# Two-layer trunk mixing windowed attention, gated delta rule and modulated SwiGLU

A Trainium2 kernel in Tile, and a series of changes to it. Each change is traced through the code, then its result is given.

For each of two layers the kernel normalises `x`, runs attention and a delta rule over 8 head steps, projects back, and then runs a SwiGLU block in 4 slices. `Weights` streams units through four `w` tiles on the Sync queue; Scalar and Vector split each unit into `wh` and `wl`, and `mm3` accumulates three products in PSUM. Generators held in `Steps` are advanced by `S.tick` between matmul groups, so head work is interleaved with the weight matmuls. Under `tc.manual_schedule()` each engine takes its instructions in the order in which the code emits them. Semaphores generated from tile accesses order the engines, and a tile gets its slot at its first write, in code order within its tag.

## The inputs

The reference program's inputs, by name, type and shape:

~~~text
x: float32 [1, 256, 2048]
c: float32 [1, 2048]
ln_mix: float32 [2, 2048]
ln_ffn: float32 [2, 2048]
w_ada: float32 [2, 2048, 12288]
b_ada: float32 [2, 12288]
w_in: float32 [2, 2048, 5392]
dn_conv_w: float32 [2, 4, 3072]
dn_a_log: float32 [2, 8]
dn_dt_bias: float32 [2, 8]
dn_norm_w: float32 [2, 128]
attn_sinks: float32 [2, 16]
w_out: float32 [2, 2048, 2048]
w_gate_up: float32 [2, 2048, 11264]
w_down: float32 [2, 5632, 2048]
ln_final: float32 [2048]
~~~

## The kernel

This version passes the check below.

~~~python
import numpy as np
import concourse.bass as bass
import concourse.tile as tile
from concourse import mybir
F32 = mybir.dt.float32
F32R = mybir.dt.float32r
AF = mybir.ActivationFunctionType
ALU = mybir.AluOpType
PSUM = bass.MemoryType.PSUM
D, T, L, H, NH, FT = 2048, 256, 2, 8, 16, 44
KT = D // 128
NF, NB = 11, 4
EPS = 1e-6
LEVELS = (1, 2, 4, 8, 16, 32, 64)
NEG = -1e30
class Cols:
    def __init__(self):
        self.n, self.at = 0, {}
    def add(self, name, n):
        self.at[name] = (self.n, n)
        self.n += n
CONST = Cols()
for _n, _w in (("ident", 128), ("triX", 256), ("ls", 128), ("amask", 256), ("ev", 1), ("cos", 256), ("sin", 256)):
    CONST.add(_n, _w)
for _b in LEVELS:
    CONST.add(f"m{_b}", 128 // _b)
PAR = Cols()
PAR.add("ln_final", 16)
for _l in range(L):
    for _n, _w in (("ln_mix", 16), ("ln_ffn", 16), ("conv", 96), ("norm_w", 1), ("sink", 16), ("a_log", 8), ("dt", 8)):
        PAR.add(f"{_n}{_l}", _w)
def constants():
    p = np.arange(128)[:, None]
    j = np.arange(128)[None, :]
    out = {"ident": p == j, "triX": np.concatenate([j >= p, np.ones((128, 128))], 1), "ls": p > j}
    own = np.where(j <= p, 0.0, NEG)
    out["amask"] = np.concatenate([np.where(j > p, 0.0, NEG), own], 1)
    out["ev"] = -1.0 * (p % 2 == 0)
    inv = 10000.0 ** (-np.arange(32, dtype=np.float32) * np.float32(2.0) / np.float32(64))
    ang = np.arange(T, dtype=np.float32)[None, :] * inv.astype(np.float32)[np.arange(128) % 32][:, None]
    out["cos"] = np.cos(ang.astype(np.float64))
    out["sin"] = np.sin(ang.astype(np.float64)) * np.where(p % 64 < 32, -1.0, 1.0)
    for b in LEVELS:
        n = np.arange(128 // b)[None, :] % (64 // b)
        out[f"m{b}"] = -1.0 * ((p // (2 * b) == n) & ((p // b) % 2 == 1))
    return np.concatenate([np.asarray(out[k], np.float32) for k in CONST.at], 1)
class Build:
    def __init__(self, tc, sb, ps):
        self.tc, self.nc, self.sb, self.ps = tc, tc.nc, sb, ps
        self.k = 0
    def t(self, tag, shape, dt=F32, bufs=None):
        self.k += 1
        return self.sb.tile(shape, dt, tag=tag, name=f"{tag}_{self.k}", bufs=bufs)
    def big(self):
        self.k += 1
        return self.ps.tile([128, 512], F32, tag="pm", name=f"pm_{self.k}", bufs=3)
    def small(self):
        self.k += 1
        return self.ps.tile([128, 512], F32, tag="psm", name=f"psm_{self.k}", bufs=5)
P_, V_ = "P", "V"
class Steps:
    def __init__(self):
        self.live = []
    def add(self, gen, phase=V_, wait=1):
        item = [gen, phase, wait]
        self.live.append(item)
        return item
    def run(self, phase):
        for item in list(self.live):
            if item[1] != phase:
                continue
            if item[2] > 0:
                item[2] -= 1
                continue
            try:
                r = next(item[0])
            except StopIteration:
                self.live.remove(item)
                continue
            item[1], item[2] = r if isinstance(r, tuple) else (r, 0)
    def tick(self, between=None):
        self.run(P_)
        if between:
            between()
        self.run(V_)
    def drain(self):
        while self.live:
            self.tick()
class Weights:
    AHEAD, SPLIT = 6, 2
    def __init__(self, b):
        self.b, self.units, self.got = b, [], {}
        self.loaded = self.used = 0
    def add(self, src, n):
        self.units.append((src, n))
    def tile(self, src):
        for u in range(2):
            self.add(src[:, u * 1024 : u * 1024 + 1024], 8)
    def quad(self, srcs):
        srcs = list(srcs)
        for u in range(2):
            for src in srcs:
                self.add(src[:, u * 1024 : u * 1024 + 1024], 8)
    def load(self, upto):
        b = self.b
        while self.loaded < min(upto, len(self.units)):
            src, n = self.units[self.loaded]
            w = b.t("w", [128, 1024], bufs=4)
            b.nc.sync.dma_start(out=w[:, : n * 128], in_=src)
            self.got[self.loaded] = [w, []]
            self.loaded += 1
    def split(self, u, part):
        if u >= len(self.units):
            return
        self.load(u + 1)
        b, n = self.b, self.units[u][1]
        w, parts = self.got[u]
        if len(parts) > part:
            return
        lo, hi = 4 * part, min(n, 4 * part + 4)
        if hi <= lo:
            return
        wh = b.t("wh", [128, 4, 128], F32R, bufs=8)
        wl = b.t("wl", [128, 4, 128], F32R, bufs=8)
        wv = w[:, lo * 128 : hi * 128].rearrange("p (k c) -> p k c", c=128)
        b.nc.scalar.copy(out=wh[:, : hi - lo, :], in_=wv)
        b.nc.vector.tensor_tensor(
            out=wl[:, : hi - lo, :], in0=wv, in1=wh[:, : hi - lo, :].bitcast(F32), op=ALU.subtract
        )
        parts.append((wh, wl))
    def pair(self, u, k):
        wh, wl = self.got[u][1][k // 4]
        return wh[:, k % 4, :], wl[:, k % 4, :]
def trunk(tc, xT, bada, crow, par, con, w_in, w_ba, w_ada, w_out, w_gu, w_dn, out):
    nc = tc.nc
    with (
        tc.tile_pool(name="sb", bufs=1) as sb,
        tc.tile_pool(name="ps", bufs=1, space=PSUM) as ps,
        tc.manual_schedule(),
    ):
        b = Build(tc, sb, ps)
        S = Steps()
        pr = b.t("par", [128, PAR.n])
        cn = b.t("con", [128, CONST.n])
        x = b.t("x", [128, KT, T])
        cs = b.t("cs", [128, D])
        mod = b.t("mod", [128, L, 96])
        nc.sync.dma_start(out=cs, in_=crow)
        nc.sync.dma_start(out=mod, in_=bada)
        nc.sync.dma_start(out=pr, in_=par)
        nc.sync.dma_start(out=x[:, 0:8, :], in_=xT[:, 0:8, :])
        nc.sync.dma_start(out=x[:, 8:16, :], in_=xT[:, 8:16, :])
        nc.sync.dma_start(out=cn, in_=con)
        def P(name, lo=0, hi=None):
            a, n = PAR.at[name]
            return pr[:, a + lo : a + (n if hi is None else hi)]
        def C(name):
            a, n = CONST.at[name]
            return cn[:, a : a + n]
        ident, triX, ls = C("ident"), C("triX"), C("ls")
        tri, ones = triX[:, 0:128], triX[:, 128:256]
        one = ones[:, 0:1]
        half_c = b.t("halfc", [128, 2, 2])
        nc.vector.memset(half_c[:, 0, :], 0.5)
        nc.vector.memset(half_c[:, 1, :], -0.5)
        W = Weights(b)
        for l in range(L):
            W.quad(w_in[l, i] for i in range(4))
            for i in range(4, 42):
                W.tile(w_in[l, i])
            for half in range(2):
                for c in range(KT):
                    W.add(w_out[l, half, c // 2][:, (c % 2) * 1024 : (c % 2) * 1024 + 1024], 8)
            W.quad(w_gu[l, f, g] for f in range(2) for g in range(2))
            for nb in range(NB):
                for f in range(2 if nb == 0 else 0, NF):
                    for g in range(2):
                        W.tile(w_gu[l, nb * NF + f, g])
                for k in range(KT):
                    W.add(w_dn[l, nb, k][:, 0:768], 6)
                    W.add(w_dn[l, nb, k][:, 768:1408], 5)
        per_layer = len(W.units) // L
        for i in range(4):
            cv = cs[:, i * 512 : i * 512 + 512]
            th = b.t("kq", [128, 512], bufs=2)
            nc.scalar.activation(out=th, in_=cv, func=AF.Tanh, scale=0.5)
            nc.vector.tensor_scalar(out=th, in0=th, scalar1=0.5, scalar2=0.5, op0=ALU.mult, op1=ALU.add)
            nc.vector.tensor_tensor(out=cv, in0=th, in1=cv, op=ALU.mult)
        class Ada:
            def __init__(self):
                self.todo = [
                    (l, m, k, i) for l in range(L) for m in (1, 0, 2, 4, 3, 5) for k in range(KT) for i in range(2)
                ]
                self.pos = {it: n for n, it in enumerate(self.todo)}
                self.nload = self.ndone = 0
                self.tiles = {}
                e = lambda l, u: l * per_layer + u - 8
                self.due = [
                    (64, 0), (160, e(0, 116)), (192, e(0, 160)), (304, e(1, 0)), (352, e(1, 116)), (384, e(1, 160))
                ]
            def want(self, u):
                lo_n, lo_u = self.due[0]
                for n, uu in self.due[1:]:
                    if u < uu:
                        return lo_n + int((n - lo_n) * (u - lo_u) / (uu - lo_u) + 0.999)
                    lo_n, lo_u = n, uu
                return lo_n
            def load(self, tag="wada", unit=0):
                l, m, k, i = self.todo[self.nload]
                w = b.t(tag, [128, 1024], bufs=4 if tag == "w" else 3)
                nc.sync.dma_start(out=w, in_=w_ada[l, m, k][:, i * 1024 : i * 1024 + 1024])
                self.tiles[self.nload] = (w, unit)
                self.nload += 1
            def compute(self, eng):
                l, m, k, i = self.todo[self.ndone]
                w, _ = self.tiles.pop(self.ndone)
                self.ndone += 1
                if i == 0:
                    self.part = b.t("n2", [128, 2], bufs=4)
                part = self.part
                ci, pi = cs[:, i * 1024 : i * 1024 + 1024], part[:, i : i + 1]
                if eng == "dve":
                    nc.vector.tensor_tensor_reduce(
                        out=w, in0=w, in1=ci, scale=1.0, scalar=0.0, op0=ALU.mult, op1=ALU.add, accum_out=pi
                    )
                else:
                    nc.gpsimd.tensor_tensor(out=w, in0=w, in1=ci, op=ALU.mult)
                    yield V_, 3
                    nc.scalar.activation(out=w, in_=w, func=AF.Copy, accum_out=pi)
                    yield V_, 1
                if i == 1:
                    at = m * 16 + k
                    nc.vector.scalar_tensor_tensor(
                        out=mod[:, l, at : at + 1], in0=part[:, 0:1], scalar=part[:, 1:2],
                        in1=mod[:, l, at : at + 1], op0=ALU.add, op1=ALU.add,
                    )
            def through(self, l, m):
                last = self.pos[l, m, KT - 1, 1]
                while self.ndone <= last:
                    if self.nload == self.ndone:
                        self.load()
                    for _ in self.compute("dve"):
                        pass
            def unit(self, u, t, ffn):
                if t == 0:
                    n = min(self.want(u + 3), len(self.todo))
                    while self.nload < n and self.nload - self.ndone < 3:
                        self.load(unit=u)
                elif t == 2 and self.nload > self.ndone and self.tiles[self.ndone][1] <= u - 2:
                    S.add(self.compute("dve" if ffn and (self.ndone // 2) % 2 else "pool"), wait=0)
        ada = Ada()
        phase = {"ffn": False}
        def M(l, m, lo=0, hi=16):
            return mod[:, l, m * 16 + lo : m * 16 + hi]
        def mm3(q, wp, a, first, last):
            wh, wl = wp
            nc.tensor.matmul(q, wh, a[:, 0, :], start=first, stop=False)
            nc.tensor.matmul(q, wh, a[:, 1, :], start=False, stop=False)
            nc.tensor.matmul(q, wl, a[:, 0, :], start=False, stop=last)
        def gemm(acts):
            q = b.big()[:, 0:T]
            n, done = len(acts), 0
            while done < n:
                u = W.used
                m = W.units[u][1]
                W.split(u, 0)
                W.split(u, 1)
                for t in range((m + 1) // 2):
                    ada.unit(u, t, phase["ffn"])
                    if t == 2:
                        W.load(u + W.AHEAD + 1)
                    S.tick((lambda: W.split(u + W.SPLIT, t // 2)) if t in (0, 2) else None)
                    for k in range(2 * t, min(m, 2 * t + 2)):
                        while acts[done + k] is None:
                            S.tick()
                        mm3(q, W.pair(u, k), acts[done + k], done + k == 0, done + k == n - 1)
                W.got.pop(u)
                W.used += 1
                done += m
            return q
        def gemm_quad(make):
            qs = [b.big() if i < 2 else b.small() for i in range(4)]
            u = W.used
            for k, a in enumerate(make()):
                for i in range(4):
                    v = u + 4 * (k // 8) + i
                    W.split(v, k % 8 // 4)
                    mm3(qs[i][:, 0:T], W.pair(v, k % 8), a, k == 0, k == KT - 1)
                    if k % 4 == 3 and k < KT - 1:
                        W.split(v + 4 * (k // 4 % 2), (k // 4 + 1) % 2)
                if k == 4:
                    W.load(u + 8)
                if k % 8 == 7:
                    for i in range(4):
                        W.got.pop(u + 4 * (k // 8) + i)
                if k > 8 and k % 2:
                    W.load(u + 8 + (k - 7) // 2)
            W.used += 8
            W.load(W.used + W.AHEAD)
            return [q[:, 0:T] for q in qs]
        def act_tile():
            return b.t("act", [128, 2, T], F32R, bufs=31)
        def split_act(src, outs, at):
            a = act_tile()
            nc.scalar.copy(out=a[:, 0, :], in_=src)
            yield V_
            nc.vector.tensor_tensor(out=a[:, 1, :], in0=src, in1=a[:, 0, :].bitcast(F32), op=ALU.subtract)
            outs[at] = a
        def power(out, in_, which):
            nc.gpsimd.tensor_tensor(out=out, in0=in_, in1=half_c[:, which, :], op=ALU.pow)
        sums = {}
        def square_in(key, k):
            sq = b.t("th", [128, T], bufs=2)
            nc.scalar.activation(out=sq, in_=x[:, k, :], func=AF.Square)
            yield V_
            if k == 0:
                sums[key] = b.t("sacc", [128, T], bufs=1)
                nc.vector.tensor_copy(out=sums[key], in_=sq)
            else:
                nc.vector.tensor_tensor(out=sums[key], in0=sums[key], in1=sq, op=ALU.add)
        def rms(key):
            s = sums[key]
            q = b.small()
            for tb in range(2):
                nc.tensor.matmul(q[:, tb : tb + 1], s[:, tb * 128 : (tb + 1) * 128], one, start=True, stop=True)
            m = b.t("n2", [128, 2], bufs=4)
            nc.vector.tensor_scalar(out=m, in0=q[:, 0:2], scalar1=1.0 / D, scalar2=EPS, op0=ALU.mult, op1=ALU.add)
            r = b.t("n2r", [128, 2], bufs=2)
            power(r, m, 1)
            dg = b.t("do", [128, 2, 128], bufs=2)
            nc.vector.tensor_tensor(
                out=dg, in0=ident.unsqueeze(1).to_broadcast([128, 2, 128]),
                in1=r.unsqueeze(2).to_broadcast([128, 2, 128]), op=ALU.mult,
            )
            q2 = b.small()
            nc.tensor.matmul(q2[:, 0:T], ones, dg.rearrange("p a c -> p (a c)"), start=True, stop=True)
            rb = b.t("ry", [128, T], bufs=2)
            nc.scalar.copy(out=rb, in_=q2[:, 0:T])
            return rb
        def normed(key, ln, l, sh, sc):
            S.drain()
            g = b.t("gain", [128, 16], bufs=2)
            nc.vector.scalar_tensor_tensor(out=g, in0=M(l, sc), scalar=1.0, in1=ln, op0=ALU.add, op1=ALU.mult)
            for v in (2, 3):
                W.split(W.used + v, 0)
            rb = rms(key)
            hs = []
            def make():
                ys = []
                def scaled(k):
                    y = b.t("cv", [128, T], bufs=4)
                    nc.vector.scalar_tensor_tensor(
                        out=y, in0=x[:, k, :], scalar=g[:, k : k + 1], in1=rb, op0=ALU.mult, op1=ALU.mult
                    )
                    ys.append(y)
                scaled(0)
                for k in range(KT):
                    if k < KT - 1:
                        scaled(k + 1)
                    a = act_tile()
                    s1 = M(l, sh, k, k + 1)
                    nc.scalar.activation(out=a[:, 0, :], in_=ys[k], func=AF.Identity, bias=s1)
                    nc.vector.scalar_tensor_tensor(
                        out=a[:, 1, :], in0=ys[k], scalar=s1, in1=a[:, 0, :].bitcast(F32), op0=ALU.add, op1=ALU.subtract
                    )
                    hs.append(a)
                    yield a
            return hs, make
        def add_x(q, gt, k, key=None):
            nc.vector.scalar_tensor_tensor(
                out=x[:, k, :], in0=q, scalar=gt[:, k : k + 1], in1=x[:, k, :], op0=ALU.mult, op1=ALU.add
            )
            if key:
                yield V_
                yield from square_in(key, k)
            if key == f"m{L}":
                yield V_
                nc.scalar.activation(out=x[:, k, :], in_=x[:, k, :], func=AF.Copy, scale=P("ln_final", k, k + 1))
        def betas(l, hs, ws, got):
            ba = b.t("ba", [128, 2, 16], bufs=1)
            for tb in range(2):
                yield P_
                q = b.small()
                for k in range(KT):
                    at = slice(tb * 128, (tb + 1) * 128)
                    nc.tensor.matmul(
                        q[:, 0:32], hs[k][:, 0, at], ws[:, k, :, :].rearrange("p a c -> p (a c)"), start=k == 0, stop=False
                    )
                    nc.tensor.matmul(q[:, 0:16], hs[k][:, 1, at], ws[:, k, 0, :], start=False, stop=k == KT - 1)
                yield V_
                lo = b.t("balo", [128, 16], bufs=1)
                nc.scalar.copy(out=lo, in_=q[:, 16:32])
                yield V_
                nc.vector.tensor_tensor(out=ba[:, tb, :], in0=q[:, 0:16], in1=lo, op=ALU.add)
            yield V_
            beta = b.t("beta", [128, 2, 8], bufs=2)
            nc.scalar.activation(out=beta, in_=ba[:, :, 0:8], func=AF.Tanh, scale=0.5)
            na = b.t("nega", [128, 8], bufs=1)
            nc.scalar.activation(out=na, in_=P(f"a_log{l}"), func=AF.Exp)
            v, u, s, s2, y = (b.t(n, [128, 2, 8], bufs=1) for n in ("sp_v", "sp_u", "sp_s", "sp_s2", "sp_y"))
            for tb in range(2):
                nc.vector.tensor_tensor(out=v[:, tb, :], in0=ba[:, tb, 8:16], in1=P(f"dt{l}"), op=ALU.add)
            nc.vector.scalar_tensor_tensor(out=u, in0=v, scalar=-1.0, in1=v, op0=ALU.mult, op1=ALU.max)
            yield V_
            nc.scalar.activation(out=u, in_=u, func=AF.Exp, scale=-1.0)
            nc.vector.tensor_scalar(out=beta, in0=beta, scalar1=0.5, scalar2=0.5, op0=ALU.mult, op1=ALU.add)
            nc.vector.tensor_scalar(out=na, in0=na, scalar1=-1.0, scalar2=None, op0=ALU.mult)
            yield V_
            nc.vector.tensor_scalar(out=s, in0=u, scalar1=2.0, scalar2=None, op0=ALU.add)
            nc.vector.reciprocal(out=s, in_=s)
            nc.vector.tensor_tensor(out=s, in0=s, in1=u, op=ALU.mult)
            nc.vector.tensor_tensor(out=s2, in0=s, in1=s, op=ALU.mult)
            nc.vector.tensor_scalar(out=y, in0=s2, scalar1=2.0 / 15, scalar2=2.0 / 13, op0=ALU.mult, op1=ALU.add)
            for n in (11, 9, 7, 5, 3, 1):
                nc.vector.tensor_tensor(out=y, in0=y, in1=s2, op=ALU.mult)
                nc.vector.tensor_scalar(out=y, in0=y, scalar1=2.0 / n, scalar2=None, op0=ALU.add)
                if n in (9, 5):
                    yield V_
            nc.vector.tensor_tensor(out=y, in0=y, in1=s, op=ALU.mult)
            g = b.t("g", [128, 2, 8], bufs=2)
            nc.vector.scalar_tensor_tensor(out=g, in0=v, scalar=0.0, in1=y, op0=ALU.max, op1=ALU.add)
            for tb in range(2):
                nc.vector.tensor_tensor(out=g[:, tb, :], in0=g[:, tb, :], in1=na, op=ALU.mult)
            got += [beta, g]
        def rope(q, res):
            xs = b.t("cv", [128, T], bufs=4)
            y = b.t("ry", [128, T], bufs=2)
            for i in range(4):
                nc.scalar.copy(out=xs[i * 32 : i * 32 + 32, :], in_=q[(i ^ 1) * 32 : (i ^ 1) * 32 + 32, :])
                if i == 1:
                    yield V_
            yield V_, 1
            nc.vector.tensor_tensor(out=y, in0=q, in1=C("cos"), op=ALU.mult)
            nc.gpsimd.tensor_tensor(out=xs, in0=xs, in1=C("sin"), op=ALU.mult)
            yield V_, 1
            nc.vector.tensor_tensor(out=y, in0=y, in1=xs, op=ALU.add)
            res.append(y)
        def kv_heads(l, qk, qv, got):
            vT = b.t("cv", [128, T], bufs=4)
            nc.scalar.copy(out=vT, in_=qv)
            res = []
            yield from rope(qk, res)
            k = res[0]
            yield P_
            v = b.t("av", [128, 2, 128], bufs=1)
            q = b.small()
            for tb in range(2):
                nc.tensor.transpose(q[:, tb * 128 : tb * 128 + 128], vT[:, tb * 128 : tb * 128 + 128], ident)
            yield V_
            kks = []
            for n in range(2):
                kk = b.t("ak", [128, T], bufs=2)
                for hh in range(2):
                    nc.scalar.copy(out=kk[hh * 64 : hh * 64 + 64, :], in_=k[n * 64 : n * 64 + 64, :])
                kks.append(kk)
            nc.vector.tensor_copy(out=v.rearrange("p a c -> p (a c)"), in_=q[:, 0:256])
            ns = b.t("nsink", [128, 16], bufs=2)
            nc.vector.tensor_scalar(out=ns, in0=P(f"sink{l}"), scalar1=-1.0, scalar2=None, op0=ALU.mult)
            got += kks + [v, ns]
        SPANS = ((0, 0, 128), (1, 128, 384))
        def attention(l, j, q, kv, outs):
            res = []
            yield from rope(q, res)
            while len(kv) < 4 or (j and outs[j - 1] is None):
                yield P_
            yield P_, 1
            q = res[0]
            kk, v, ns = kv[j // 4], kv[2], kv[3]
            vh = v[:, :, (j // 4) * 64 : (j // 4) * 64 + 64]
            rd = b.t("ard", [128, 2, 2], bufs=2)
            ss, sms = [b.small() for _ in range(2)], []
            for lo, hi, k0, k1 in ((0, 128, 0, 128), (128, 384, 0, 256)):
                for hh in range(2):
                    at = slice(hh * 64, hh * 64 + 64)
                    c0 = min(lo, 128)
                    nc.tensor.matmul(ss[hh][:, lo:hi], q[at, c0 : c0 + 128], kk[at, k0:k1], start=True, stop=True)
            for hh in range(2):
                yield V_
                h, s = 2 * j + hh, ss[hh]
                sm = b.t("w3", [128, 384], bufs=5)
                mx = b.t("amx", [128, 2], bufs=2)
                for tb, lo, hi in SPANS:
                    ma = C("amask")[:, 128:256] if tb == 0 else C("amask")
                    nc.vector.tensor_tensor_reduce(
                        out=sm[:, lo:hi], in0=s[:, lo:hi], in1=ma, scale=1.0, scalar=-3e38,
                        op0=ALU.add, op1=ALU.max, accum_out=mx[:, tb : tb + 1],
                    )
                nm = b.t("anm", [128, 2], bufs=2)
                nc.vector.tensor_scalar(
                    out=nm, in0=mx, scalar1=-0.125, scalar2=ns[:, h : h + 1], op0=ALU.mult, op1=ALU.min
                )
                sms.append((sm, nm))
            for hh in range(2):
                yield V_
                sm, nm = sms[hh]
                h = 2 * j + hh
                den = b.t("aden", [128, 2], bufs=2)
                es = b.t("aes", [128, 2], bufs=2)
                for tb, lo, hi in SPANS:
                    nc.scalar.activation(
                        out=sm[:, lo:hi], in_=sm[:, lo:hi], func=AF.Exp, bias=nm[:, tb : tb + 1], scale=0.125,
                        accum_out=den[:, tb : tb + 1],
                    )
                nc.scalar.activation(out=es, in_=nm, func=AF.Exp, bias=P(f"sink{l}", h, h + 1))
                sms[hh] = (sm, den, es)
            pts = []
            for hh in range(2):
                yield P_, 1
                sm, den, es = sms[hh]
                qt = b.small()
                for i in range(3):
                    nc.tensor.transpose(qt[:, i * 128 : i * 128 + 128], sm[:, i * 128 : i * 128 + 128], ident)
                yield V_
                nc.vector.tensor_tensor(out=den, in0=den, in1=es, op=ALU.add)
                nc.vector.reciprocal(out=rd[:, :, hh], in_=den)
                pt = b.t("w3", [128, 384], bufs=5)
                nc.scalar.copy(out=pt, in_=qt[:, 0:384])
                pts.append(pt)
            yield P_, 1
            pv = b.small()
            for hh in range(2):
                pt = pts[hh]
                o0, o1 = (pv[:, tb * 128 + hh * 64 : tb * 128 + hh * 64 + 64] for tb in range(2))
                nc.tensor.matmul(o0, pt[:, 0:128], vh[:, 0, :], start=True, stop=True)
                nc.tensor.matmul(o1, pt[:, 128:256], vh[:, 0, :], start=True, stop=False)
                nc.tensor.matmul(o1, pt[:, 256:384], vh[:, 1, :], start=False, stop=True)
            yield V_
            o = b.t("do", [128, 4, 64], bufs=2)
            nc.vector.tensor_tensor(
                out=o, in0=pv[:, 0:256].rearrange("p (a c) -> p a c", c=64),
                in1=rd.rearrange("p a c -> p (a c)").unsqueeze(2).to_broadcast([128, 4, 64]), op=ALU.mult,
            )
            yield P_, 1
            of = o.rearrange("p a c -> p (a c)")
            qo = b.small()
            for tb in range(2):
                nc.tensor.transpose(qo[:, tb * 128 : tb * 128 + 128], of[:, tb * 128 : tb * 128 + 128], ident)
            yield V_
            got = [None]
            yield from split_act(qo[:, 0:T], got, 0)
            outs[j] = got[0]
        def twice_silu(out, y):
            th = b.t("th", [128, T], bufs=2)
            nc.scalar.activation(out=th, in_=y, func=AF.Tanh, scale=0.5)
            yield V_
            nc.vector.scalar_tensor_tensor(out=out, in0=th, scalar=1.0, in1=y, op0=ALU.add, op1=ALU.mult)
        def conv_silu(l, out, q, ct, st, name):
            cw = P(f"conv{l}", ct * 4, ct * 4 + 4)
            y = b.t("cv", [128, T], bufs=4)
            nc.scalar.activation(out=y, in_=q, func=AF.Copy, scale=cw[:, 3:4])
            yield V_
            for d in (1, 2, 3):
                nc.vector.scalar_tensor_tensor(
                    out=y[:, d:], in0=q[:, : T - d], scalar=cw[:, 3 - d : 4 - d], in1=y[:, d:], op0=ALU.mult, op1=ALU.add
                )
                if d == 2:
                    yield V_
            yield V_
            yield from twice_silu(out, y)
            st[name] = out
        def gate(q, st):
            z = b.t("z", [128, T], bufs=2)
            yield from twice_silu(z, q)
            st["z"] = z
        def pairs(ap, s):
            return ap.rearrange("p (m two b) -> p m two b", two=2, b=s)
        ytl = {}
        for s in LEVELS:
            ytl[s] = b.t(f"Y{s}", [128, 256])
            nc.gpsimd.memset(ytl[s], 0.0)
        def delta(l, h, st, outs):
            while len(st["bg"]) < 2:
                yield V_
            beta, g = st["bg"]
            gt = b.t("w3", [128, 384], bufs=5)
            nc.gpsimd.tensor_scalar(out=gt[:, 0:256], in0=triX, scalar1=g[:, 0, h : h + 1], scalar2=None, op0=ALU.mult)
            nc.gpsimd.tensor_scalar(out=gt[:, 256:384], in0=tri, scalar1=g[:, 1, h : h + 1], scalar2=None, op0=ALU.mult)
            yield P_, 3
            qe = b.small()
            nc.tensor.matmul(qe[:, 0:256], ls, gt[:, 0:256], start=True, stop=False)
            nc.tensor.matmul(qe[:, 128:256], ones, gt[:, 256:384], start=False, stop=True)
            nc.tensor.matmul(qe[:, 256:384], ls, gt[:, 256:384], start=True, stop=True)
            yield V_
            E = b.t("w3", [128, 384], bufs=5)
            nc.scalar.activation(out=E, in_=qe[:, 0:384], func=AF.Exp)
            yield V_
            ed = E.rearrange("p (a c) -> p a c", c=128)
            for i in (0, 2):
                nc.gpsimd.affine_select(
                    out=ed[:, i, :], in_=ed[:, i, :], pattern=[[1, 128]], compare_op=ALU.is_ge, fill=0.0,
                    base=0, channel_multiplier=-1,
                )
            while "q" not in st or "k" not in st or (h > 1 and outs[h - 2] is None):
                yield P_
            yield P_
            kq = st["kq"]
            g1, g2 = b.small(), b.small()
            kqf = kq.rearrange("p a c -> p (a c)")
            nc.tensor.matmul(g1, kq[:, 0, 0:128], kqf, start=True, stop=True)
            nc.tensor.matmul(g2[:, 0:256], kq[:, 0, 128:256], kq[:, :, 128:256], start=True, stop=True)
            yield V_
            sk = b.t("sk", [128, 2], bufs=2)
            junk = b.t("junk", [128, 128], bufs=2)
            for tb, src in ((0, g1[:, 0:128]), (1, g2[:, 0:128])):
                nc.vector.tensor_tensor_reduce(
                    out=junk, in0=src, in1=ident, scale=1.0, scalar=4 * EPS, op0=ALU.mult, op1=ALU.add,
                    accum_out=sk[:, tb : tb + 1],
                )
            sc = b.t("sc", [128, 2], bufs=2)
            nc.vector.reciprocal(out=sc, in_=sk)
            nc.vector.tensor_tensor(out=sc, in0=sc, in1=beta[:, :, h], op=ALU.mult)
            rk = b.t("rk", [128, 2], bufs=2)
            power(rk, sk, 0)
            yield V_
            B = b.t("B", [128, 2, 384], bufs=2)
            nc.vector.scalar_tensor_tensor(
                out=B[:, :, 0:256], in0=g1.rearrange("p (a c) -> p a c", a=2), scalar=sc[:, 0:1],
                in1=E[:, 0:256].unsqueeze(1).to_broadcast([128, 2, 256]), op0=ALU.mult, op1=ALU.mult,
            )
            yield V_
            nc.vector.scalar_tensor_tensor(
                out=B[:, :, 256:384], in0=g2[:, 0:256].rearrange("p (a c) -> p a c", a=2), scalar=sc[:, 1:2],
                in1=E[:, 256:384].unsqueeze(1).to_broadcast([128, 2, 128]), op0=ALU.mult, op1=ALU.mult,
            )
            MT = B[:, 0, :]
            U = b.t("U", [128, 256], bufs=2)
            Wi = b.t("W", [128, 256], bufs=2)
            U3, MT3 = U.rearrange("p (a c) -> p a c", a=2), MT.rearrange("p (a c) -> p a c", a=3)
            ident2 = ident.unsqueeze(1).to_broadcast([128, 2, 128])
            sq, qn, V = None, None, None
            for s in LEVELS:
                yield P_, 1
                Y = ytl[s]
                qy = b.small()
                for blk in range(2):
                    src = ident if s == 1 else Wi[:, blk * 128 : blk * 128 + 128]
                    nc.tensor.matmul(
                        qy[:, blk * 64 : blk * 64 + 64], MT3[:, 2 * blk, :], pairs(src, s)[:, :, 0, :], start=True, stop=True
                    )
                yield V_
                if s == 1:
                    for blk in range(2):
                        nc.gpsimd.affine_select(
                            out=U3[:, blk, :], in_=MT3[:, 2 * blk, :], pattern=[[1, 128]], compare_op=ALU.is_equal,
                            fill=0.0, base=-1, channel_multiplier=-1,
                        )
                nc.vector.tensor_tensor(
                    out=pairs(Y, s)[:, :, 0, :], in0=qy[:, 0:128].rearrange("p (m b) -> p m b", b=s),
                    in1=C(f"m{s}").unsqueeze(2).to_broadcast([128, 128 // s, s]), op=ALU.mult,
                )
                if s == 1:
                    nc.vector.tensor_tensor(
                        out=Wi.rearrange("p (a c) -> p a c", a=2), in0=Y.rearrange("p (a c) -> p a c", a=2),
                        in1=ident2, op=ALU.add,
                    )
                    yield V_
                    nc.vector.scalar_tensor_tensor(
                        out=U3, in0=U3, scalar=C("ev"), in1=ident2, op0=ALU.mult, op1=ALU.add,
                    )
                    continue
                yield P_, 1
                qu = b.small()
                if s < 64:
                    for blk in range(2):
                        bs = slice(blk * 128, blk * 128 + 128)
                        nc.tensor.matmul(
                            qu[:, 128 + blk * 64 : 192 + blk * 64], U[:, bs], pairs(Y[:, bs], s)[:, :, 0, :],
                            start=True, stop=True,
                        )
                for blk in range(2):
                    bs = slice(blk * 128, blk * 128 + 128)
                    nc.tensor.matmul(
                        qu[:, blk * 64 : blk * 64 + 64], Y[:, bs], pairs(U[:, bs], s)[:, :, 1, :], start=True, stop=True
                    )
                if s == 16:
                    for tb in range(2):
                        nc.tensor.matmul(
                            qu[:, 256 + tb : 257 + tb], sq[:, tb * 128 : tb * 128 + 128], one, start=True, stop=True
                        )
                if s == 8:
                    while "v" not in st:
                        yield P_
                    vT, qv = st["v"], b.small()
                    for tb in range(2):
                        nc.tensor.transpose(qv[:, tb * 128 : tb * 128 + 128], vT[:, tb * 128 : tb * 128 + 128], ident)
                yield V_
                if s < 64:
                    we = pairs(Wi, s)[:, :, 0, :]
                    nc.vector.tensor_tensor(
                        out=we, in0=we, in1=qu[:, 128:256].rearrange("p (m b) -> p m b", b=s), op=ALU.add
                    )
                uo = pairs(U, s)[:, :, 1, :]
                nc.vector.tensor_tensor(out=uo, in0=uo, in1=qu[:, 0:128].rearrange("p (m b) -> p m b", b=s), op=ALU.add)
                if s == 4:
                    nc.vector.tensor_scalar(out=rk, in0=rk, scalar1=0.25, scalar2=None, op0=ALU.mult)
                if s == 8:
                    V = b.t("V", [128, 2, 128], bufs=2)
                    for tb in range(2):
                        nc.scalar.activation(
                            out=V[:, tb, :], in_=qv[:, tb * 128 : tb * 128 + 128], func=AF.Copy,
                            scale=rk[:, tb : tb + 1],
                        )
                    sq = b.t("cv", [128, T], bufs=4)
                    nc.scalar.activation(out=sq, in_=kq[:, 1, :], func=AF.Square)
                if s == 16:
                    qn = b.t("qn", [128, 2], bufs=2)
                    nc.vector.tensor_scalar(
                        out=qn, in0=qu[:, 256:258], scalar1=32 * EPS, scalar2=128 * EPS * EPS, op0=ALU.mult, op1=ALU.add
                    )
            y = b.t("dy", [128, 2, 128], bufs=2)
            yield P_, 1
            q1 = b.small()
            nc.tensor.matmul(q1[:, 0:128], U[:, 0:128], V[:, 0, :], start=True, stop=True)
            yield V_
            nc.scalar.copy(out=y[:, 0, :], in_=q1[:, 0:128])
            yield P_, 1
            q1 = b.small()
            nc.tensor.matmul(q1[:, 0:128], MT[:, 128:256], y[:, 0, :], start=True, stop=True)
            yield V_
            nc.vector.tensor_tensor(out=V[:, 1, :], in0=V[:, 1, :], in1=q1[:, 0:128], op=ALU.subtract)
            yield P_, 1
            q2 = b.small()
            nc.tensor.matmul(q2[:, 0:128], U[:, 128:256], V[:, 1, :], start=True, stop=True)
            yield V_
            nc.scalar.copy(out=y[:, 1, :], in_=q2[:, 0:128])
            yield P_, 1
            I = B[:, 1, :]
            qo = b.small()
            nc.tensor.matmul(qo[:, 0:128], I[:, 0:128], y[:, 0, :], start=True, stop=True)
            nc.tensor.matmul(qo[:, 128:256], I[:, 128:256], y[:, 0, :], start=True, stop=False)
            nc.tensor.matmul(qo[:, 128:256], I[:, 256:384], y[:, 1, :], start=False, stop=True)
            yield V_
            so = b.t("so", [128, 2], bufs=2)
            for tb in range(2):
                junk = b.t("junk", [128, 128], bufs=2)
                nc.scalar.activation(
                    out=junk, in_=qo[:, tb * 128 : tb * 128 + 128], func=AF.Square, accum_out=so[:, tb : tb + 1]
                )
            yield V_
            nc.vector.scalar_tensor_tensor(out=so, in0=so, scalar=1.0 / 128, in1=qn, op0=ALU.mult, op1=ALU.add)
            f = b.t("f", [128, 2], bufs=2)
            power(f, so, 1)
            yield V_, 1
            o = b.t("do", [128, 2, 128], bufs=2)
            for tb in range(2):
                nc.scalar.activation(
                    out=o[:, tb, :], in_=qo[:, tb * 128 : tb * 128 + 128], func=AF.Copy, scale=f[:, tb : tb + 1]
                )
            yield P_, 1
            while "z" not in st or (h == H - 1 and "end" not in st):
                yield P_
            qt = b.small()
            for tb in range(2):
                nc.tensor.transpose(qt[:, tb * 128 : tb * 128 + 128], o[:, tb, :], ident)
            yield V_
            y2 = b.t("dn", [128, T], bufs=2)
            nc.vector.scalar_tensor_tensor(
                out=y2, in0=qt[:, 0:T], scalar=nw[l], in1=st["z"], op0=ALU.mult, op1=ALU.mult
            )
            yield V_
            yield from split_act(y2, outs, h)
        def swiglu(qg, qu, mids, f):
            sg = b.t("th", [128, T], bufs=2)
            nc.scalar.activation(out=sg, in_=qg, func=AF.Silu)
            yield V_
            md = b.t("dn", [128, T], bufs=2)
            nc.vector.tensor_tensor(out=md, in0=qu, in1=sg, op=ALU.mult)
            yield V_
            yield from split_act(md, mids, f)
        nw = []
        for l in range(L):
            t_ = b.t(f"nw{l}", [128, 1])
            nc.vector.tensor_scalar(out=t_, in0=P(f"norm_w{l}"), scalar1=0.5, scalar2=None, op0=ALU.mult)
            nw.append(t_)
        for n in range(6):
            ada.load("wada" if n % 2 else "w")
        for k in range(KT):
            for _ in square_in("m0", k):
                pass
        for n in range(64):
            for _ in ada.compute("dve"):
                pass
            if ada.nload < 64:
                ada.load("wada" if ada.nload % 2 else "w")
        W.load(4)
        for l in range(L):
            phase["ffn"] = False
            ada.through(l, 0)
            hs, make = normed(f"m{l}", P(f"ln_mix{l}"), l, 0, 1)
            wba = b.t("cv", [128, 16, 16], bufs=4)
            nc.sync.dma_start(out=wba, in_=w_ba[l])
            qk, qv, qq, qk0 = gemm_quad(make)
            kv, bgs = [], []
            ws = b.t("kq", [128, 16, 2, 16], F32R, bufs=2)
            nc.scalar.copy(out=ws[:, :, 0, :], in_=wba)
            nc.vector.tensor_tensor(out=ws[:, :, 1, :], in0=wba, in1=ws[:, :, 0, :].bitcast(F32), op=ALU.subtract)
            S.add(kv_heads(l, qk, qv, kv))
            S.add(betas(l, hs, ws, bgs))
            at_out, dn_out = [None] * 8, [None] * 8
            for h in range(H):
                S.add(attention(l, h, gemm(hs) if h else qq, kv, at_out))
                while h > 1 and dn_out[h - 2] is None:
                    S.tick()
                kq = b.t("kq", [128, 2, T], bufs=2)
                st = {"kq": kq, "bg": bgs}
                S.add(conv_silu(l, kq[:, 0, :], gemm(hs) if h else qk0, 8 + h, st, "k"))
                S.add(delta(l, h, st, dn_out))
                S.add(conv_silu(l, kq[:, 1, :], gemm(hs), h, st, "q"))
                vT = b.t("cv", [128, T], bufs=4)
                S.add(conv_silu(l, vT, gemm(hs), 16 + h, st, "v"))
                S.add(gate(gemm(hs), st))
            st["end"] = True
            ada.through(l, 2)
            for k in range(KT):
                S.add(add_x(gemm(at_out), M(l, 2), k))
            for k in range(KT):
                S.add(add_x(gemm(dn_out), M(l, 2), k, f"f{l}"))
            ada.through(l, 3)
            hs, make = normed(f"f{l}", P(f"ln_ffn{l}"), l, 3, 4)
            phase["ffn"] = True
            for nb in range(NB):
                mids = [None] * NF
                if nb == 0:
                    qs = gemm_quad(make)
                    for f in range(2):
                        S.add(swiglu(*qs[2 * f : 2 * f + 2], mids, f))
                for f in range(0 if nb else 2, NF):
                    S.add(swiglu(gemm(hs), gemm(hs), mids, f))
                if nb == 0:
                    ada.through(l, 5)
                for k in range(KT):
                    S.add(add_x(gemm(mids), M(l, 5), k, f"m{l + 1}" if nb == NB - 1 else None))
        S.drain()
        rb = rms(f"m{L}").unsqueeze(1).to_broadcast([128, 2, T])
        for i, k in enumerate(range(0, KT, 2)):
            eng = nc.gpsimd if i in (2, 5) else nc.vector
            eng.tensor_tensor(out=x[:, k : k + 2, :], in0=x[:, k : k + 2, :], in1=rb, op=ALU.mult)
            nc.sync.dma_start(out=out[:, k : k + 2, :], in_=x[:, k : k + 2, :])
def kernel(**inputs):
    import concourse.bacc as bacc
    from concourse.bass_utils import run_bass_kernel_spmd
    a = {k: np.asarray(v) for k, v in inputs.items()}
    cc = np.ascontiguousarray
    def col(v):
        return v.reshape(-1, 128).T
    def row(v):
        return np.broadcast_to(v[None, :], (128, v.size))
    pars = {"ln_final": col(a["ln_final"])}
    for l in range(L):
        pars[f"ln_mix{l}"] = col(a["ln_mix"][l])
        pars[f"ln_ffn{l}"] = col(a["ln_ffn"][l])
        pars[f"conv{l}"] = a["dn_conv_w"][l].reshape(4, 24, 128).transpose(2, 1, 0).reshape(128, 96)
        pars[f"norm_w{l}"] = a["dn_norm_w"][l][:, None]
        pars[f"sink{l}"] = row(a["attn_sinks"][l])
        pars[f"a_log{l}"] = row(a["dn_a_log"][l])
        pars[f"dt{l}"] = row(a["dn_dt_bias"][l])
    order = [5136, 5264]
    for h in range(H):
        order += [4112 + 128 * h, 1024 + 128 * h, 128 * h, 2048 + 128 * h, 3072 + 128 * h]
    w_in = a["w_in"].reshape(L, KT, 128, -1)
    ins = {
        "xT": cc(a["x"][0].T.reshape(KT, 128, T).transpose(1, 0, 2)),
        "bada": cc(a["b_ada"].reshape(L, 96, 128).transpose(2, 0, 1)),
        "crow": cc(row(a["c"][0])),
        "par": cc(np.concatenate([pars[k] for k in PAR.at], 1)),
        "con": constants(),
        "w_in": cc(np.stack([w_in[..., c : c + 128] for c in order], 1).transpose(0, 1, 3, 2, 4)).reshape(L, 42, 128, 2048),
        "w_ba": cc(w_in[..., 4096:4112].transpose(0, 2, 1, 3)),
        "w_ada": cc(a["w_ada"].reshape(L, D, 6, KT, 128).transpose(0, 2, 3, 4, 1)),
        "w_out": cc(
            a["w_out"].reshape(L, 2, 8, 128, 8, 2, 128)[:, ::-1].transpose(0, 1, 4, 3, 5, 2, 6)
        ).reshape(L, 2, 8, 128, 2048),
        "w_gu": cc(a["w_gate_up"].reshape(L, KT, 128, 2, FT, 128).transpose(0, 4, 3, 2, 1, 5)).reshape(L, FT, 2, 128, 2048),
        "w_dn": cc(a["w_down"].reshape(L, NB, NF, 128, KT, 128).transpose(0, 1, 4, 3, 2, 5)).reshape(
            L, NB, KT, 128, NF * 128
        ),
    }
    nc = bacc.Bacc("TRN2", target_bir_lowering=False, num_devices=1)
    args = [nc.dram_tensor(n, v.shape, mybir.dt.from_np(v.dtype), kind="ExternalInput").ap() for n, v in ins.items()]
    args.append(nc.dram_tensor("out", (128, KT, T), F32, kind="ExternalOutput").ap())
    with tile.TileContext(nc) as tc:
        trunk(tc, *args)
    r = run_bass_kernel_spmd(nc, [ins], core_ids=[0])
    y = np.asarray(r.results[0]["out"]).transpose(1, 0, 2).reshape(D, T)
    return cc(y.T)[None]
~~~

## The check

Each version is built for the chip and then run in the instruction-level simulator with its race detector on. The run must end, and the outputs must be finite and agree with the reference within bounds. A version can fail by a data race (a PSUM bank conflict among them), a semaphore race, a deadlock, NaN or inf, wrong values, a read of memory that it has not written, or a refusal by the build. The simulator fills memory that was never written with NaN and refuses most reads of bytes that still belong to an earlier tile. Tile gives a tile its slot at its first write; tiles of one tag take their slots in the order in which the code first writes them, while other ready work may be reordered; a deadlock over slots is found when the kernel is built.

## Change 1, to the kernel above

~~~diff
--- before.py
+++ after.py
@@ -341,27 +341,22 @@
             S.drain()
             g = b.t("gain", [128, 16], bufs=2)
             nc.vector.scalar_tensor_tensor(out=g, in0=M(l, sc), scalar=1.0, in1=ln, op0=ALU.add, op1=ALU.mult)
-            for v in (2, 3):
-                W.split(W.used + v, 0)
             rb = rms(key)
+            for v in range(4):
+                for part in range(2):
+                    W.split(W.used + v, part)
             hs = []
             def make():
-                ys = []
-                def scaled(k):
-                    y = b.t("cv", [128, T], bufs=4)
+                for k in range(KT):
+                    y = b.t("th", [128, T], bufs=2)
                     nc.vector.scalar_tensor_tensor(
                         out=y, in0=x[:, k, :], scalar=g[:, k : k + 1], in1=rb, op0=ALU.mult, op1=ALU.mult
                     )
-                    ys.append(y)
-                scaled(0)
-                for k in range(KT):
-                    if k < KT - 1:
-                        scaled(k + 1)
                     a = act_tile()
                     s1 = M(l, sh, k, k + 1)
-                    nc.scalar.activation(out=a[:, 0, :], in_=ys[k], func=AF.Identity, bias=s1)
+                    nc.scalar.activation(out=a[:, 0, :], in_=y, func=AF.Identity, bias=s1)
                     nc.vector.scalar_tensor_tensor(
-                        out=a[:, 1, :], in0=ys[k], scalar=s1, in1=a[:, 0, :].bitcast(F32), op0=ALU.add, op1=ALU.subtract
+                        out=a[:, 1, :], in0=y, scalar=s1, in1=a[:, 0, :].bitcast(F32), op0=ALU.add, op1=ALU.subtract
                     )
                     hs.append(a)
                     yield a
~~~

`normed` now runs `rms` before splitting both parts of four weight units, and `make` writes each `y` to a two-slot `th` tile without computing one ahead. Two things are to be checked: whether every later `wh` and `wl` tile in `gemm_quad` gets a slot whose readers can finish first, and whether each `y` in `th` stays intact until both its readers are done.

Tags `wh` and `wl` have 8 slots each, and one `W.split` writes one tile of each, covering 4 values of `k`. At the first quad, four units in two parts fill all 8. Before later quads `gemm` has already split two of the units, and the loop adds the remaining 4 tiles. In `gemm_quad` every split call for units `u` to `u + 3` returns at `if len(parts) > part`. The four part 0 splits at `k == 7` can reuse tiles whose matmuls are those of `k` 0 to 3; the part 1 splits at `k == 11` can reuse tiles whose matmuls are those of `k` 4 to 7. Each slot waits only on work emitted earlier.

`S.drain()` has emptied the steps and `gemm_quad` never ticks, so only `y` takes `th` slots there. Tile k + 2 follows both reads of tile k in code: Scalar's into `a[:, 0, :]` and Vector's into `a[:, 1, :]`. The slot is granted after both. Scalar's read needs only `y`, its bias and an `act` slot, so no wait points forward.

Verdict: it passes the check.

Result: the version passed the check.

## Change 2, to the kernel above

~~~diff
--- before.py
+++ after.py
@@ -165,17 +165,17 @@
         nc.vector.memset(half_c[:, 1, :], -0.5)
         W = Weights(b)
         for l in range(L):
-            W.quad(w_in[l, i] for i in range(4))
-            for i in range(4, 42):
-                W.tile(w_in[l, i])
+            for i in range(42):
+                for u in range(2):
+                    W.add(w_in[l, i][:, u * 1024 : u * 1024 + 1024], 8)
             for half in range(2):
                 for c in range(KT):
                     W.add(w_out[l, half, c // 2][:, (c % 2) * 1024 : (c % 2) * 1024 + 1024], 8)
-            W.quad(w_gu[l, f, g] for f in range(2) for g in range(2))
             for nb in range(NB):
-                for f in range(2 if nb == 0 else 0, NF):
+                for f in range(NF):
                     for g in range(2):
-                        W.tile(w_gu[l, nb * NF + f, g])
+                        for u in range(2):
+                            W.add(w_gu[l, nb * NF + f, g][:, u * 1024 : u * 1024 + 1024], 8)
                 for k in range(KT):
                     W.add(w_dn[l, nb, k][:, 0:768], 6)
                     W.add(w_dn[l, nb, k][:, 768:1408], 5)
@@ -376,7 +376,14 @@
             if key == f"m{L}":
                 yield V_
                 nc.scalar.activation(out=x[:, k, :], in_=x[:, k, :], func=AF.Copy, scale=P("ln_final", k, k + 1))
-        def betas(l, hs, ws, got):
+        def betas(l, hs, got):
+            w = b.t("cv", [128, 16, 16], bufs=4)
+            nc.sync.dma_start(out=w, in_=w_ba[l])
+            yield V_, 5
+            ws = b.t("kq", [128, 16, 2, 16], F32R, bufs=2)
+            nc.scalar.copy(out=ws[:, :, 0, :], in_=w)
+            yield V_
+            nc.vector.tensor_tensor(out=ws[:, :, 1, :], in0=w, in1=ws[:, :, 0, :].bitcast(F32), op=ALU.subtract)
             ba = b.t("ba", [128, 2, 16], bufs=1)
             for tb in range(2):
                 yield P_
@@ -787,15 +794,10 @@
             phase["ffn"] = False
             ada.through(l, 0)
             hs, make = normed(f"m{l}", P(f"ln_mix{l}"), l, 0, 1)
-            wba = b.t("cv", [128, 16, 16], bufs=4)
-            nc.sync.dma_start(out=wba, in_=w_ba[l])
             qk, qv, qq, qk0 = gemm_quad(make)
             kv, bgs = [], []
-            ws = b.t("kq", [128, 16, 2, 16], F32R, bufs=2)
-            nc.scalar.copy(out=ws[:, :, 0, :], in_=wba)
-            nc.vector.tensor_tensor(out=ws[:, :, 1, :], in0=wba, in1=ws[:, :, 0, :].bitcast(F32), op=ALU.subtract)
             S.add(kv_heads(l, qk, qv, kv))
-            S.add(betas(l, hs, ws, bgs))
+            S.add(betas(l, hs, bgs))
             at_out, dn_out = [None] * 8, [None] * 8
             for h in range(H):
                 S.add(attention(l, h, gemm(hs) if h else qq, kv, at_out))
~~~

The weight units of `w_in` and `w_gu` are listed source by source, and `betas` now loads `w_ba` and splits it into `ws` itself. Two things are to be checked: whether the `cv` and `kq` tiles in `betas` get slots without a circular wait, and whether unit `u + 4 * (k // 8) + i` in `gemm_quad` holds half `k // 8` of source `i`.

`gemm_quad` ends with `W.used` at 8, so `W.load(W.used + W.AHEAD)` queues units 12 and 13 on Sync. Tag `w` has 4 slots. Unit 12 takes that of unit 8 once `gemm` splits it; units 9 to 12 then hold all four and unit 13 waits. The earliest release is unit 10's, by `W.split(10, 1)` in the tick at `t == 2`.

The tick at `t == 1` runs `betas`, whose `w_ba` load stands behind unit 13 on Sync. The sequencer waits before it dispatches a DMA (the Trainium skill, "DMA: Bandwidth & Descriptors"), so that load is not issued. Next, `attention` first writes its `xs`, also tag `cv`, on Scalar; it must follow the first write of `w` in `betas`, so Scalar stops. The copy of `W.split(10, 1)` is behind it, unit 10 keeps its slot, and the circle closes. `ws` in `kq` comes only after `yield V_, 5`.

Unit `u + 1` is now source 0's second half, where `gemm_quad` expects source 1's first. Those wrong values come second: the deadlock is found at build.

Verdict: it deadlocks.

Result: the version deadlocked.

~~~text
DeadlockException: Deadlock detected!
Tile w_221_797 (needed by I-798, InstDMACopy from kernel.py::109) is waiting for a slot of tag 'w' of pool 'sb' (bufs=4); all of that tag's slots are held by w_210_723, w_215_759, w_219_793, w_220_795.
If the tiles on a line above must be live at the same time, raise bufs= for their tag or give some of them another tag.
  line 883, in kernel: with tile.TileContext(nc) as tc:
~~~

## Change 3, to the kernel above

~~~diff
--- before.py
+++ after.py
@@ -376,7 +376,11 @@
             if key == f"m{L}":
                 yield V_
                 nc.scalar.activation(out=x[:, k, :], in_=x[:, k, :], func=AF.Copy, scale=P("ln_final", k, k + 1))
-        def betas(l, hs, ws, got):
+        def betas(l, hs, w, got):
+            ws = b.t("kq", [128, 16, 2, 16], F32R, bufs=2)
+            nc.scalar.copy(out=ws[:, :, 0, :], in_=w)
+            yield V_
+            nc.vector.tensor_tensor(out=ws[:, :, 1, :], in0=w, in1=ws[:, :, 0, :].bitcast(F32), op=ALU.subtract)
             ba = b.t("ba", [128, 2, 16], bufs=1)
             for tb in range(2):
                 yield P_
@@ -791,11 +795,8 @@
             nc.sync.dma_start(out=wba, in_=w_ba[l])
             qk, qv, qq, qk0 = gemm_quad(make)
             kv, bgs = [], []
-            ws = b.t("kq", [128, 16, 2, 16], F32R, bufs=2)
-            nc.scalar.copy(out=ws[:, :, 0, :], in_=wba)
-            nc.vector.tensor_tensor(out=ws[:, :, 1, :], in0=wba, in1=ws[:, :, 0, :].bitcast(F32), op=ALU.subtract)
             S.add(kv_heads(l, qk, qv, kv))
-            S.add(betas(l, hs, ws, bgs))
+            S.add(betas(l, hs, wba, bgs))
             at_out, dn_out = [None] * 8, [None] * 8
             for h in range(H):
                 S.add(attention(l, h, gemm(hs) if h else qq, kv, at_out))
~~~

The split of `wba` into `ws` moves from just after `gemm_quad` into the first steps of the `betas` generator. Two things are to be checked: whether the four `cv` slots serve `wba` and the tiles of `kv_heads`, `attention` and `conv_silu` without a circular wait between engines, and whether `ws` and the first `kq` tile get their `kq` slots in an order that can complete.

`kv_heads`, `betas`, `attention` and `conv_silu` enter with `wait=1`, so the tick at `t == 1` of unit 8 first runs them, in that order. `wba` still holds a `cv` slot; `vT` and `xs` of `kv_heads` and `xs` of `attention` take the other three. `y` of `conv_silu` is a fifth tile, so its `nc.scalar.activation` waits.

Both `xs` need Scalar copies behind that activation. `vT` needs transposes behind unit 9's matmuls, whose `wh` copies are also behind it. `wba` needs the Vector subtract after `yield V_`, run at `t == 2`, where `between` first emits `W.split(10, 1)`. Scalar and Vector queues are strict FIFO (the Trainium skill, "PSUM — Partial Sum Buffer"). The activation waits for `wba`, `wba` for its subtract, that for the split's subtract ahead of it, and that for its `wh` copy behind the activation. Units 9 to 12 keep the four `w` slots, so unit 13's load stalls too.

In `kq`, `ws` is written before head 0's `kq`, and two slots hold both; that order could complete.

Verdict: it deadlocks.

Result: the version deadlocked.

~~~text
DeadlockException: Deadlock detected!
Tile w_222_799 (needed by I-800, InstDMACopy from kernel.py::109) is waiting for a slot of tag 'w' of pool 'sb' (bufs=4); all of that tag's slots are held by w_211_725, w_216_761, w_220_795, w_221_797.
Tile cv_240_839 (needed by I-840, InstActivation from kernel.py::554) is waiting for a slot of tag 'cv' of pool 'sb' (bufs=4); all of that tag's slots are held by cv_148_447, cv_234_827, cv_235_829, cv_238_835.
If the tiles on a line above must be live at the same time, raise bufs= for their tag or give some of them another tag.
  line 882, in kernel: with tile.TileContext(nc) as tc:
~~~

## Change 4, on top of change 1

~~~diff
--- before.py
+++ after.py
@@ -371,7 +371,11 @@
             if key == f"m{L}":
                 yield V_
                 nc.scalar.activation(out=x[:, k, :], in_=x[:, k, :], func=AF.Copy, scale=P("ln_final", k, k + 1))
-        def betas(l, hs, ws, got):
+        def betas(l, hs, w, got):
+            ws = b.t("kq", [128, 16, 2, 16], F32R, bufs=2)
+            nc.scalar.copy(out=ws[:, :, 0, :], in_=w)
+            yield V_
+            nc.vector.tensor_tensor(out=ws[:, :, 1, :], in0=w, in1=ws[:, :, 0, :].bitcast(F32), op=ALU.subtract)
             ba = b.t("ba", [128, 2, 16], bufs=1)
             for tb in range(2):
                 yield P_
@@ -786,11 +790,8 @@
             nc.sync.dma_start(out=wba, in_=w_ba[l])
             qk, qv, qq, qk0 = gemm_quad(make)
             kv, bgs = [], []
-            ws = b.t("kq", [128, 16, 2, 16], F32R, bufs=2)
-            nc.scalar.copy(out=ws[:, :, 0, :], in_=wba)
-            nc.vector.tensor_tensor(out=ws[:, :, 1, :], in0=wba, in1=ws[:, :, 0, :].bitcast(F32), op=ALU.subtract)
             S.add(kv_heads(l, qk, qv, kv))
-            S.add(betas(l, hs, ws, bgs))
+            S.add(betas(l, hs, wba, bgs))
             at_out, dn_out = [None] * 8, [None] * 8
             for h in range(H):
                 S.add(attention(l, h, gemm(hs) if h else qq, kv, at_out))
~~~

With `make` keeping its `y` tiles in `th`, the split of `wba` into `ws` moves into the `betas` generator. Two things are to be checked: whether both halves of `ws` are written before the matmuls in `betas` read them, and whether a `cv` tile first written while `wba` is live can get its slot without blocking work that the last read of `wba` needs.

In `betas`, Scalar writes `ws[:, :, 0, :]`, then after `yield V_` Vector writes `ws[:, :, 1, :]`, and only after `yield P_` do matmuls read `ws[:, k, :, :]`. Those reads touch both halves, so they depend on both writes; that order stands.

`make` uses `th`, so when `gemm_quad` returns `wba` occupies one of four `cv` slots. The tick at `t == 1` of unit 8 gives the other three to `vT` and `xs` in `kv_heads` and to `xs` in `attention`. `conv_silu` then writes a fifth, `y`, by a Scalar activation, which waits. The remaining `rope` copies into both `xs` lie behind it on Scalar, and `vT`'s transposes follow matmuls of unit 9 whose `wh` copies lie behind it too.

The last read of `wba` is the Vector subtract at `t == 2`. That tick emits `W.split(10, 1)` first, so its subtract is ahead on Vector and needs a `wh` copy queued after the activation. Both queues are strict FIFO (the Trainium skill, "PSUM — Partial Sum Buffer"): the circle is closed. Units 9 to 12 hold all four `w` slots, so unit 13 also waits.

Verdict: it deadlocks.

Result: the version deadlocked.

~~~text
DeadlockException: Deadlock detected!
Tile cv_240_839 (needed by I-840, InstActivation from kernel.py::549) is waiting for a slot of tag 'cv' of pool 'sb' (bufs=4); all of that tag's slots are held by cv_160_471, cv_234_827, cv_235_829, cv_238_835.
Tile w_222_799 (needed by I-800, InstDMACopy from kernel.py::109) is waiting for a slot of tag 'w' of pool 'sb' (bufs=4); all of that tag's slots are held by w_210_723, w_215_759, w_220_795, w_221_797.
If the tiles on a line above must be live at the same time, raise bufs= for their tag or give some of them another tag.
  line 877, in kernel: with tile.TileContext(nc) as tc:
~~~
